# A change to a kernel

A Trainium2 kernel in raw Bass. Each change is traced through the code before it is run; then its result is given, and at the end why.

## The inputs

From the reference program:

~~~python
D_MODEL = 2048
BATCH = 1
SEQ = 512
DEPTH = 2
GRID_W = 64
CTX_LEN = 256
HEAD_DIM = 128
N_Q_HEADS = 12
N_KV_HEADS = 4
GQA_GROUP = N_Q_HEADS // N_KV_HEADS
WINDOW = 128
BLOCK = WINDOW
ATTN_WIDTH = N_Q_HEADS * HEAD_DIM
KV_WIDTH = N_KV_HEADS * HEAD_DIM
FOURIER_WIDTH = D_MODEL - ATTN_WIDTH
FOURIER_GROUPS = 4
FOURIER_GROUP_DIM = FOURIER_WIDTH // FOURIER_GROUPS
MIX0_WIDTH = ATTN_WIDTH + FOURIER_WIDTH
SPLIT0 = (ATTN_WIDTH, ATTN_WIDTH + KV_WIDTH, ATTN_WIDTH + 2 * KV_WIDTH,
          ATTN_WIDTH + 2 * KV_WIDTH + FOURIER_WIDTH)
IN0_WIDTH = ATTN_WIDTH + 2 * KV_WIDTH + FOURIER_WIDTH + MIX0_WIDTH
POOL_WINDOWS = (2, 4, 8, 16)
POOL_GROUPS = len(POOL_WINDOWS)
POOL_WIDTH = D_MODEL
POOL_GROUP_DIM = POOL_WIDTH // POOL_GROUPS
IN1_WIDTH = 2 * POOL_WIDTH
ROPE_BASE = 10000.0
ROPE_PAIRS_PER_AXIS = HEAD_DIM // 4
RMS_EPS = 1e-6
kernel_name = "hybrid_swa_fourier_pool_prefix_dit"
_drawn_inputs = setup_inputs
def setup_inputs(seed: int = 0) -> dict:
    key = jax.random.key(seed)
    ks = jax.random.split(key, 20)
    D = D_MODEL
    nrm = jax.random.normal
    f32 = jnp.float32
    return {
        "x": nrm(ks[0], (BATCH, SEQ, D), f32),
        "c": nrm(ks[1], (BATCH, D), f32),
        "ctx": nrm(ks[2], (BATCH, CTX_LEN, D), f32),
        "c_ctx": nrm(ks[3], (D,), f32),
        "l0_norm": 1.0 + 0.1 * nrm(ks[4], (D,), f32),
        "l0_w_mod": nrm(ks[5], (D, 3 * D), f32) * (0.5 * D ** -0.5),
        "l0_b_mod": 0.02 * nrm(ks[6], (3 * D,), f32),
        "l0_w_in": nrm(ks[7], (D, IN0_WIDTH), f32) * D ** -0.5,
        "l0_sink": nrm(ks[8], (N_Q_HEADS,), f32),
        "l0_w_f": nrm(ks[9], (FOURIER_GROUPS, FOURIER_GROUP_DIM, FOURIER_GROUP_DIM), f32) * FOURIER_GROUP_DIM ** -0.5,
        "l0_w_out": nrm(ks[10], (MIX0_WIDTH, D), f32) * MIX0_WIDTH ** -0.5,
        "l1_norm": 1.0 + 0.1 * nrm(ks[11], (D,), f32),
        "l1_w_mod": nrm(ks[12], (D, 3 * D), f32) * (0.5 * D ** -0.5),
        "l1_b_mod": 0.02 * nrm(ks[13], (3 * D,), f32),
        "l1_w_in": nrm(ks[14], (D, IN1_WIDTH), f32) * D ** -0.5,
        "l1_w_grp": nrm(ks[15], (POOL_GROUPS, POOL_GROUP_DIM, POOL_GROUP_DIM), f32) * POOL_GROUP_DIM ** -0.5,
        "l1_scale": 1.0 + 0.1 * nrm(ks[16], (POOL_WIDTH,), f32),
        "l1_w_out": nrm(ks[17], (POOL_WIDTH, D), f32) * POOL_WIDTH ** -0.5,
        "final_norm": 1.0 + 0.1 * nrm(ks[18], (D,), f32),
    }
def setup_inputs(seed=0):
    import zlib
    import numpy as np
    out = dict(_drawn_inputs(seed))
    spreads = {}
    factors = {'ctx': 4.68,
     'l0_norm': 4.558,
     'l0_b_mod': 7.149,
     'l0_sink': 8.0,
     'l1_b_mod': 4.23,
     'l1_scale': 15.145,
     'l1_norm': 3.361}
    for name, (base, spread) in spreads.items():
        noise = np.random.default_rng([zlib.crc32(name.encode()), seed]).standard_normal(out[name].shape)
        drawn = base * np.exp(spread * noise) if base else spread * noise
        out[name] = __import__('jax').numpy.asarray(drawn.astype(out[name].dtype))
    for name, factor in factors.items():
        out[name] = (out[name] * factor).astype(out[name].dtype)
    return out
~~~

## The kernel

This version passes the check below. Parts that the changes do not touch are left out, as marked.

~~~python
from contextlib import ExitStack
import numpy as np
import concourse.bass as bass
from concourse import mybir
P = 128
D = 2048
SEQ = 512
CTX = 256
KT = D // P
GROUP = 4
QUADRANT = P // 4
COLS = GROUP * P
HALVES = KT // 2
HEADS, KV_HEADS = 12, 4
GQA = HEADS // KV_HEADS
BLOCKS = SEQ // P
CTX_TILES = CTX // P
STEPS = BLOCKS * GQA
# ... lines 19 to 25 left out
RAW_SLOTS = 4
# ... lines 27 to 31 left out
BATCH_SLOTS = 4
# ... lines 33 to 61 left out
    def __init__(self, eng, sem):
        self.eng, self.sem, self.base, self.n = eng, sem, 0, 0
    def link(self, ins):
        self.n += 1
        ins.then_inc(self.sem, 1)
        self.eng.wait_ge(self.sem, self.base + self.n)
def block_tiles(n):
    return max(n - 1, 0), min(n + 2, BLOCKS)
def key_tiles(k):
    first, end = block_tiles(k // GQA)
    return end - first + CTX_TILES
def score_width(k):
    return key_tiles(k) * P + 1
SLOTS = 16
UNIT_SLOTS = (2, 4, 6, 8, 10, 12, 13)
QUERY_SLOTS = (2, 5, 8)
PAIR_SLOTS = (4, 7, 10, 13)
# ... lines 79 to 86 stand in the diff
LATE_BANKS = [(0, 0, 6), (0, 1, 7), (1, 0, 0), (1, 1, 1), (2, 0, 2), (3, 0, 3), (2, 1, 4), (3, 1, 5)]
HALVED = HALVES - 3
OUTPUTS_BESIDE = (0, 2, 5, 6)
TURNED_EARLY = 1
MIXER_SLOT, FFT_SLOT = 5, 1
def opening_steps(start, counts, steady, total):
    at, steps = 0, []
    for k in range(BATCHES + 2):
        n = counts[k - start] if 0 <= k - start < len(counts) else steady * (k >= start)
        end = {BATCHES: total - GROUP, BATCHES + 1: total}.get(k, at + n)
        steps.append(range(at, end))
        at = end
    return steps
KEY_STEPS = opening_steps(3, (2, 1, 1, 0, 0, 1, 1, 1, 1) + (0, 2) * 10, 0, GROUP * HALVES)
CONTEXT_STEPS = opening_steps(7, (4, 0, 0, 0, 2) + (0, 2) * 10, 0, GROUP * HALVES)
SUM_X_STEP, SUM_C_STEP = 1, 5
AWAKE_STEP, AWAKE_PRODUCTS = 3, 5
CONTEXT_SLOTS = 4
BY_TILES = 2
SPLIT_ORDER = [(p, v) for p in range(PAIRS) for v in range(2)]
def split_at(p, v):
    return 2 * SPLIT_ORDER.index((p, v))
# ... lines 109 to 117 left out
def build(nc, mod0, weights, modb, cond_in, xT, ctxT, vectors, wf, final_in, ident_in, masks_in, rope_in, dft_tok_in,
          dft_ch_in, edges_in, outT, turn_scratch, inverse_scratch, row_scratch):
    with ExitStack() as whole:
        def sb(name, shape, dt, scope=whole):
            return scope.enter_context(nc.sbuf_tensor(name, shape, dt))
        def sem(name):
            return whole.enter_context(nc.semaphore(name))
# ... lines 125 to 144 left out
        cond_row = sb("cond_row", [P, D], F32)
# ... lines 146 to 148 left out
        tok_stat = sb("tok_stat", [P, 2, BLOCKS], F32)
        kv_cols = 2 * (SEQ + CTX) * KV_HEADS + 2 * SEQ
        with ExitStack() as s:
# ... lines 152 to 163 left out
            with ExitStack() as z:
                pt_hi = sb("pt_hi", [P, 5, GQA * P], F32R, z)
                pt_lo = sb("pt_lo", [P, 5, GQA * P], F32R, z)
                q_hi = sb("q_hi", [P, 2, GQA, P], F32R, z)
                q_lo = sb("q_lo", [P, 2, GQA, P], F32R, z)
                k_hi = sb("k_hi", [P, SEQ + CTX], F32R, z)
                k_lo = sb("k_lo", [P, SEQ + CTX], F32R, z)
                v_hi = sb("v_hi", [P, BLOCKS + CTX_TILES, P], F32R, z)
                v_lo = sb("v_lo", [P, BLOCKS + CTX_TILES, P], F32R, z)
                rowsum = sb("rowsum", [P, 2, GQA], F32, z)
                inverse = sb("inverse", [P, 2, GQA], F32, z)
            with ExitStack() as z:
                pooled = sb("pooled", [P, KT, SEQ], F32, z)
        with ExitStack() as s:
            p_hi = sb("p_hi", [P, GROUP, SEQ], F32R, s)
            p_lo = sb("p_lo", [P, GROUP, SEQ], F32R, s)
            ubuf = sb("ubuf", [P, GROUP, WIDE], F32, s)
            rstd = sb("rstd", [P, SEQ], F32, s)
        def kv_part(at, shape):
            n = int(np.prod(shape))
            view = kvmem[:, at:at + n]
            return view if len(shape) == 1 else view.rearrange("p (a b) -> p a b", a=shape[0])
        k_keys, k_values, k_kc, k_vc, k_rope, _ = starts(*[n * KV_HEADS for n in (SEQ, SEQ, CTX, CTX)], 2 * SEQ)
        keys = kv_part(k_keys, [KV_HEADS, SEQ])
        values = kv_part(k_values, [BLOCKS, KV_HEADS * P])
        keys_c = kv_part(k_kc, [KV_HEADS, CTX])
        values_c = kv_part(k_vc, [CTX_TILES, KV_HEADS * P])
        probs_cols = 5 * P + 1
        probs = [kv_part(k_rope, [probs_cols]), tmp[:].rearrange("p a n -> p (a n)")[:, 0:probs_cols]]
# ... lines 193 to 200 stand in the diff
        rstd_c = kv_part(k_kc + SEQ, [CTX])
        sum_c = kv_part(k_kc + SEQ, [2 * CTX])
        mod_turned = kvmem[:, k_vc:k_vc + P]
        cond_cols = kv_part(k_vc + COLS, [KT, 32])
        last_hi, last_lo = ([t[:, 0:2], t[:, 2:4]] for t in (p_hi, p_lo))
        ssum, ssum_hi, ssum_lo = ubuf[:, 0, 0:SEQ], p_hi[:, 0], p_lo[:, 0]
        ps = whole.enter_context(nc.psum_tensor("ps", [P, 8, 512], F32))
        ps_flat = ps[:].rearrange("p b n -> p (b n)")
        ROW_BANKS, TOK_BANK, ROOT_BANK = (6, 7), 4, 5
        halves = (slice(0, HALF), slice(HALF, SEQ))
        half_banks = [[ps[:, BANKS[B_O1 + 3][m], half] for m in range(GROUP)] for half in halves]
        half_blocks = ((0, 1), (2, 3))
        finals = pooled[:].rearrange("p a n -> p (a n)")[:, 0:KT * HALF].rearrange("p (t n) -> p t n", t=KT)
        late_finals = pooled[:].rearrange("p a n -> p (a n)")[:, KT * HALF:].rearrange("p (b g n) -> p b g n", b=2, g=GROUP)
        final_rows = cond_row[:, 0:COLS]
        renormed = [ubuf[:, m, 0:SEQ] for m in range(GROUP)]
        row_tanh = tmp[:].rearrange("p a n -> p (a n)")[:, 0:D // 2]
        mod_units = [raw[:, j] for j in range(RAW_SLOTS)] + [
            t.rearrange("p (a n) -> p a n", a=2) for t in (modchunk[:, 0], modchunk[:, 1], cond_row[:, 0:D // 2], cond_row[:, D // 2:D])]
        last_squares = [tmp[:, 0, 0:SEQ], tmp[:, 1, 0:SEQ], scratch[:], ubuf[:, 1, 0:SEQ]]
        eye = ubuf[:, 3, 0:P]
# ... lines 222 to 229 stand in the diff
        batch_landed = [sem(f"batch_landed{i}") for i in range(4)]
        first_key_landed, key_landed = sem("first_key_landed"), sem("key_landed")
        x_landed = [sem(f"x_landed{i}") for i in range(4)]
        res_landed = sem("res_landed")
        ctx_landed, vec_landed, rope_landed = sem("ctx_landed"), sem("vec_landed"), sem("rope_landed")
        fft_landed, attn_landed, stored = sem("fft_landed"), sem("attn_landed"), sem("stored")
        ones_ready, own = sem("ones_ready"), sem("own")
        cond_tanh, cond_ready = sem("cond_tanh"), sem("cond_ready")
        mod_used, mod0_ready, tokens_summed = sem("mod_used"), sem("mod0_ready"), sem("tokens_summed")
        sinks_ready, sink_placed, masking_begun = sem("sinks_ready"), sem("sink_placed"), sem("masking_begun")
        acc_step, modv_ready = sem("acc_step"), sem("modv_ready")
        cond_row_landed, cond_row_tanh = sem("cond_row_landed"), sem("cond_row_tanh")
        cond_row_ready = sem("cond_row_ready")
        squared, sq_summed, sq_added = sem("squared"), sem("sq_summed"), sem("sq_added")
        ctx_added, ctx_root_ready = sem("ctx_added"), sem("ctx_root_ready")
        ctx_root_spread, ctx_eye_landed = sem("ctx_root_spread"), sem("ctx_eye_landed")
        ssum_hi_ready, ssum_lo_ready = sem("ssum_hi_ready"), sem("ssum_lo_ready")
        ssum_done, var_ready, rstd_ready = sem("ssum_done"), sem("var_ready"), sem("rstd_ready")
        hi_ready, lo_ready, weights_used = sem("hi_ready"), sem("lo_ready"), sem("weights_used")
        tile_ready, split_hi, split_done = sem("tile_ready"), sem("split_hi"), sem("split_done")
        bank_done, bank_free = sem("bank_done"), sem("bank_free")
        cbank_done, cbank_free = sem("cbank_done"), sem("cbank_free")
        roped = sem("roped")
        mixer_done, mixer_ready = sem("mixer_done"), sem("mixer_ready")
        ft_done, ft_ready, fft_done, fft_free = sem("ft_done"), sem("ft_ready"), sem("fft_done"), sem("fft_free")
        fold_ready, odd_ready = sem("fold_ready"), sem("odd_ready")
        swapped, swap_begun, piece_hi, piece_ready = sem("swapped"), sem("swap_begun"), sem("piece_hi"), sem("piece_ready")
# ... lines 257 to 263 stand in the diff
        row_stored, row_back = sem("row_stored"), sem("row_back")
        pt_hi_ready, pt_ready, pv_done, y_done = sem("pt_hi_ready"), sem("pt_ready"), sem("pv_done"), sem("y_done")
        tanh_done = sem("tanh_done")
        ubuf_free = sem("ubuf_free")
        p_hi_ready, p_ready, p_used = sem("p_hi_ready"), sem("p_ready"), sem("p_used")
        grp_free = sem("grp_free")
        gain_ready = sem("gain_ready")
        tok_summed, tok_ready, root_ready = sem("tok_summed"), sem("tok_ready"), sem("root_ready")
        root_spread, eye_landed = sem("root_spread"), sem("eye_landed")
        half_added = sem("half_added")
        gained, out_ready = sem("gained"), sem("out_ready")
        late_turned, late_scaled, final_landed = sem("late_turned"), sem("late_scaled"), sem("final_landed")
        def context_square(j):
            slot = (j - 1) % CONTEXT_SLOTS
            return (tmp, rope)[slot // 2][:, slot % 2, 0:2 * CTX] if j else sum_c
        ctx_eye = pooled[:, 4, 0:P]
        block = whole.enter_context(nc.Block())
        @block.sync
        def _(sp):
            def load(src, slot):
                sp.dma_start(raw[:, slot].rearrange("p a n -> p (a n)"), src).then_inc(raw_landed[slot], 16)
            def load_batch(k):
                for r in range(2):
                    slot = 2 * (k % BATCH_SLOTS) + r
                    landed = raw_landed[slot] if slot < RAW_SLOTS else batch_landed[slot - RAW_SLOTS]
                    sp.dma_start(mod_units[slot].rearrange("p a n -> p (a n)"), mod0[2 * k + r]).then_inc(landed, 16)
            for q in range(4):
                sp.dma_start(main[:, 4 * q:4 * q + 4].rearrange("p t n -> p (t n)"), xT[q]).then_inc(x_landed[q], 16)
            for k in range(BATCHES):
                if k >= BATCH_SLOTS:
                    sp.wait_ge(mod_used, k + 1 - BATCH_SLOTS)
                load_batch(k)
                if k % GROUP == GROUP - 1 and k < BY_TILES * GROUP:
                    u = k // GROUP
                    if u:
                        sp.wait_ge(lo_ready, u)
                    sp.dma_start(key_raw.rearrange("p a n -> p (a n)"), weights[u]).then_inc(first_key_landed, 16)
                if k == GROUP - 1:
                    sp.dma_start(ctx_t.rearrange("p t n -> p (t n)"), ctxT).then_inc(ctx_landed, 16)
                    sp.dma_start(ctx_eye, ident_in).then_inc(ctx_eye_landed, 16)
            for j in range(RAW_SLOTS):
                sp.wait_ge(mod_used, BATCHES - 3 + j // 2)
                load(weights[HALVES + j], j)
            def load_units(first, end):
                with sp.Fori(first, end) as q:
                    for j in range(RAW_SLOTS):
                        sp.wait_ge(lo_ready, q * RAW_SLOTS + (HALVES + j + 1 - RAW_SLOTS))
                        load(weights[q * RAW_SLOTS + (HALVES + j)], j)
# ... lines 312 to 331 stand in the diff
                sp.dma_start(inverse_scratch[b % 2], inverse[:, b % 2]).then_inc(inverse_written[b % 2], 16)
            def fetch_inverse(i, n):
                b = i * BLOCKS + n
                sp.wait_ge(inverse_written[b % 2], 16 * (b // 2 + 1))
                if b >= 2:
                    sp.wait_ge(y_done, b - 1)
                sp.dma_start(inverse_rows[b % 2], inverse_scratch[b % 2:b % 2 + 1].rearrange("o q j -> o (q j)").broadcast_to([P, GQA * P])
                             ).then_inc(inverse_landed[b % 2], 16)
            before_heads = G_Z * HALVES + 6
            load_units(1, (before_heads - HALVES) // RAW_SLOTS)
            for u in range(before_heads // RAW_SLOTS * RAW_SLOTS, before_heads):
                load_unit(u)
            sp.wait_ge(acc_step, M_O * HALVES)
            for i in range(KV_HEADS):
# ... lines 346 to 361 stand in the diff
            after_heads = G_O * HALVES + 6
            for u in range(after_heads, after_heads + 2):
                load_unit(u)
            load_units(after_heads // RAW_SLOTS - 1, (G_END - 1) * HALVES // RAW_SLOTS)
            for t in range(0, KT, 2):
                sp.wait_ge(out_ready, t + 2)
                sp.dma_start(outT[0, t // 2], finals[:, t:t + 2].rearrange("p t n -> p (t n)")).then_inc(stored, 16)
            for j, (g, b, _) in enumerate(LATE_BANKS):
                if j % 2 == 0:
                    sp.wait_ge(late_scaled, j // 2 + 1)
                else:
                    sp.wait_ge(out_ready, KT + j // 2 + 1)
                sp.dma_start(outT[1, b * GROUP + g], late_finals[:, b, g]).then_inc(stored, 16)
            sp.wait_ge(stored, 16 * (KT // 2 + len(LATE_BANKS)))
        @block.gpsimd
        def _(pool):
            def load(src, slot):
                pool.dma_start(modchunk[:, slot], src).then_inc(chunk_landed[slot], 16)
# ... lines 380 to 384 left out
                load_keys(u)
            pool.dma_start(rope[:], rope_in).then_inc(rope_landed, 16)
            pool.wait_ge(mod_used, BATCHES)
            pool.dma_start(cond_row[:], cond_in).then_inc(cond_row_landed, 16)
            pool.wait_ge(lo_ready, HALVES)
            pool.wait_ge(split_done, H_MIX0)
            pool.dma_start(edges, edges_in).then_inc(attn_landed, 16)
            pool.dma_start(masks[:].rearrange("p a n -> p (a n)"), masks_in).then_inc(attn_landed, 16)
            for j in range(2):
                load(modb[j], j)
            def load_chunks(first, end):
                with pool.Fori(first, end) as q:
                    for j in range(2):
                        pool.wait_ge(acc_step, q * 2 + (j - 1))
                        load(modb[q * 2 + j], j)
            pool.wait_ge(cond_row_ready, 2)
# ... lines 401 to 409 stand in the diff
        @block.scalar
        def _(act):
            def hi(n, j, grp=0, free=True):
                if isinstance(n, int) and n == G_K and j < HALVES:
                    landed, first = (first_key_landed, 0) if j < BY_TILES else (key_landed, BY_TILES)
                    act.wait_ge(landed, (j + 1 - first) * 16)
                    src = key_raw
                else:
                    act.wait_ge(raw_landed[j % RAW_SLOTS], (n * 2 + (j // RAW_SLOTS - 1 + RAW_LANDINGS)) * 16)
                    src = raw[:, j % RAW_SLOTS]
                if grp is None:
                    act.wait_ge(p_used, 2 * (j - 2) + 2)
                elif free and j <= HALVES:
                    act.wait_ge(weights_used, (n - grp) * (HALVES - 1) + (j - 1))
                last = isinstance(n, int) and n == G_END - 1 and HALVES - 2 <= j < HALVES
                nc.scalar.copy(last_hi[j - HALVES] if last else w_hi[:, j % 2], src).then_inc(hi_ready, 1)
# ... lines 426 to 439 left out
            def split(index, x, dst, bias=None):
                act.wait_ge(tile_ready, index + 1 - (KT if index >= H_L1 else 0))
                if bias is None:
                    ins = nc.scalar.copy(dst, x)
# ... lines 444 to 446 left out
            def group(n, b, evac=None, ctx_banks=None, side=None, grp=0, begun=False):
# ... lines 448 to 452 left out
                if evac:
                    for m in range(GROUP):
                        act.wait_ge(bank_done, b * GROUP + m + 1)
                        nc.scalar.copy(evac(m), ps[:, BANKS[b][m]]).then_inc(bank_free, 1)
# ... lines 457 to 484 left out
            nc.scalar.copy(rstd_c, ps[:, 5, 0:CTX]).then_inc(rstd_ready, 1)
# ... lines 486 to 493 left out
            for k in range(2):
# ... lines 495 to 499 left out
                nc.scalar.activation(row_tanh, cond_row[:, half], ACT.Tanh, scale=0.5).then_inc(cond_row_tanh, 1)
# ... lines 501 to 522 left out
            def keys_and_first_queries(i):
                piece(k_hi[:, 0:SEQ], keys[:, i])
                piece(k_hi[:, SEQ:], keys_c[:, i])
                piece(q_hi[:, 0], main[:, i * GQA + FG:(i + 1) * GQA + FG, 0:P])
            for m in range(GROUP):
                act.wait_ge(bank_done, m + 1)
                nc.scalar.copy(keys[:, m], ps[:, BANKS[B_K][m]]).then_inc(bank_free, 1)
# ... lines 530 to 535 left out
            def copy_mixers(s):
                if s == MIXER_SLOT:
                    for g in range(FG):
                        act.wait_ge(mixer_done, 2 * (g // 2) + 2)
                        nc.scalar.copy(mixer[:, g], ps[:, 4 + g // 2, (g % 2) * 2 * P:(g % 2 + 1) * 2 * P]
                                       ).then_inc(mixer_ready, 1)
            group(G_F, B_F, lambda m: main[:, m], side=copy_mixers)
            def fourier_beside(s):
                g, f = s - FFT_SLOT, s - FFT_SLOT - 1
                if 0 <= g < FG:
# ... lines 546 to 548 left out
                    nc.scalar.copy(half_ft[:, g % 2].rearrange("p t n -> p (t n)"),
                                   ps_flat[:, 0:FT_TILES * P]).then_inc(ft_ready, 1)
                if 0 <= f < FG:
# ... lines 552 to 555 left out
                    nc.scalar.copy(main[:, f, 0:HALF + 1:HALF], out[:, 0:QUARTER + 1:QUARTER])
                    nc.scalar.copy(tmp[:, f % 2, 0:SEQ - S_ODD], out[:, S_ODD:]).then_inc(odd_ready, 1)
# ... lines 558 to 572 left out
                    act.wait_ge(bank_free, b * GROUP + (m + 1))
                    act.wait_ge(sq_added, added + (m + 1))
                    nc.scalar.activation(tmp[:, m % 2, 0:SEQ], main[:, t0 + m], ACT.Square).then_inc(squared, 1)
            def reload_x(q):
                act.wait_ge(split_done, H_MIX0 + 4 * q + 4)
                act.dma_start(main[:, 4 * q:4 * q + 4].rearrange("p t n -> p (t n)"), xT[q]).then_inc(res_landed, 16)
            def place_sink(i, k):
                width, g = score_width(k), i * STEPS + k
                if g >= 2:
                    act.wait_ge(turned, g - 1)
                nc.scalar.copy(probs[k % 2][:, width - 1:width],
                               vec[:, i * GQA + V_SINK + k % GQA:i * GQA + V_SINK + k % GQA + 1]).then_inc(sink_placed, 1)
            def exponent(i, k):
                width, b = score_width(k), i * BLOCKS + k // GQA
                act.wait_ge(negmax_ready, i * STEPS + (k + 1))
                nc.scalar.activation(probs[k % 2][:, 0:width], probs[k % 2][:, 0:width], ACT.Exp,
                                     bias=stat[:, 1, k % 2:k % 2 + 1], scale=-1.0,
# ... lines 590 to 599 stand in the diff
                    if k == slot:
                        begin_swap(tile, tile)
                        swap_rows(main[:, tile], scratch, range(0, P // 2, 32))
                    elif k == slot + 1:
                        swap_rows(main[:, tile], scratch, range(P // 2, P, 32)).then_inc(swapped, 1)
            def attention(i):
                first, last = i == 0, i == KV_HEADS - 1
                for k in range(SLOTS):
                    if k == 1:
                        if not first:
                            act.wait_ge(pv_done, i * BLOCKS)
                        piece(v_hi[:, 0:BLOCKS], values[:, :, i * P:(i + 1) * P])
                        piece(v_hi[:, BLOCKS:], values_c[:, :, i * P:(i + 1) * P])
                    if k in QUERY_SLOTS:
                        n = QUERY_SLOTS.index(k) + 1
                        if n >= 2:
                            act.wait_ge(scores_done, i * STEPS + GQA * (n - 1))
                        piece(q_hi[:, n % 2], main[:, i * GQA + FG:(i + 1) * GQA + FG, n * P:(n + 1) * P])
                    if k < STEPS and (k or first):
                        exponent(i, k)
                    if k < STEPS - 1:
# ... lines 621 to 628 stand in the diff
                        for t in (2 * PAIR_SLOTS.index(k), 2 * PAIR_SLOTS.index(k) + 1):
                            split(H_MIX0 + t, main[:, t], h_hi[:, t])
                    if last and k == 9:
                        reload_x(0)
                    if k == NEXT_KEYS and not last:
                        act.wait_ge(scores_done, (i + 1) * STEPS)
                        if i:
                            act.wait_ge(roped, 3 * GROUP + 2 * i)
                        keys_and_first_queries(i + 1)
                        place_sink(i + 1, 0)
                    if k == NEXT_SCORES and not last:
                        act.wait_ge(turned, (i + 1) * STEPS)
                        tanh_bank(i + B_Z, i * GROUP + T_MIX0, 0)
                        exponent(i + 1, 0)
                if last:
                    reload_x(1)
                    act.wait_ge(bank_done, (B_Z + GROUP) * GROUP)
                    hi(i + G_Z, HALVES + 1)
                    act.wait_ge(turned, (i + 1) * STEPS)
# ... lines 648 to 656 left out
            for i in range(KV_HEADS):
# ... lines 658 to 680 left out
            def pooled_hi(g, kt):
# ... lines 682 to 684 left out
                nc.scalar.copy(p_hi[:, kt], pooled[:, GROUP * g + kt]).then_inc(p_hi_ready, 1)
# ... lines 686 to 688 left out
            def root_beside(s):
                if s == 0:
                    act.wait_ge(sq_added, SUM_1)
                    nc.scalar.copy(ssum_hi, ssum).then_inc(ssum_hi_ready, 1)
# ... lines 693 to 774 left out
        def _(dve):
# ... lines 776 to 784 left out
            def job(cg, j):
                half = j % 2
                dve.wait_ge(chunk_landed[half], (cg * GROUP + (j // 2 + 1)) * 16)
                nc.vector.tensor_tensor_reduce(
                    out=modchunk[:, half], in0=modchunk[:, half], in1=cond_row[:, half * (D // 2):(half + 1) * (D // 2)],
# ... lines 790 to 843 left out
            def split(index, x, hi_part, dst, shift=None):
                dve.wait_ge(split_hi, index + 1)
# ... lines 846 to 877 left out
            def add_squares(index, added, tiles=range(GROUP)):
                for m in tiles:
                    dve.wait_ge(squared, index + (m + 1))
# ... lines 881 to 909 left out
            def modulation(p):
# ... lines 911 to 913 left out
                turned = mod_turned.rearrange("p (a t q) -> p a t q", a=2, q=QUADRANT)[:, :, :, 0:2]
# ... lines 915 to 956 left out
            for k in range(2):
                half = slice(k * (D // 2), (k + 1) * (D // 2))
                dve.wait_ge(cond_row_tanh, k + 1)
                nc.vector.scalar_tensor_tensor(out=cond_row[:, half], in0=row_tanh, scalar=1.0,
                                               in1=cond_row[:, half], op0=ALU.add,
# ... lines 962 to 1011 left out
            def keys_and_first_queries(i):
                piece(i * PIECES + 1, k_lo[:, 0:SEQ], keys[:, i], k_hi[:, 0:SEQ])
                piece(i * PIECES + 2, k_lo[:, SEQ:], keys_c[:, i], k_hi[:, SEQ:])
                piece(i * PIECES + 3, q_lo[:, 0], main[:, i * GQA + FG:(i + 1) * GQA + FG, 0:P], q_hi[:, 0])
# ... lines 1016 to 1020 left out
            def maximum(i, k):
                par, last, n = k % 2, score_width(k) - 1, k // GQA
                masked, raw_scores = probs[par][:, 0:last], ps_flat[:, S_END - last:S_END]
                if n < BLOCKS - 1:
# ... lines 1025 to 1028 left out
                dve.wait_ge(scores_done, i * STEPS + (k + 1))
                dve.wait_ge(sink_placed, i * STEPS + (k + 1))
                dve.sem_inc(masking_begun, 1)
                nc.vector.tensor_tensor_reduce(
                    out=masked, in0=raw_scores, in1=mask, scale=-SCALE, scalar=probs[par][:, last:last + 1],
                    op0=ALU.add, op1=ALU.min, accum_out=stat[:, 1, par:par + 1]).then_inc(negmax_ready, 1)
            def turn_blocks(i, k):
                g, cols = i * STEPS + k, key_tiles(k) * P
                dve.wait_ge(exp_done, g + 1)
                if g >= 2:
                    dve.wait_ge(written[g % 2], 16 * (g // 2))
                nc.vector.transpose(blocks_out[g % 2][:, 0:cols].rearrange("p (j t c) -> p j t c", j=4, c=QUADRANT),
                                    probs[k % 2][:, 0:cols].rearrange("p (t j c) -> p j t c", j=4, c=QUADRANT)).then_inc(turned, 1)
            def invert_sums(i, n):
                b = i * BLOCKS + n
                if b >= 2:
                    dve.wait_ge(inverse_written[b % 2], 16 * (b // 2))
# ... lines 1046 to 1052 stand in the diff
                dve.wait_ge(pv_done, b + 1)
                dve.wait_ge(inverse_landed[b % 2], 16 * (b // 2 + 1))
                nc.vector.tensor_tensor(main[:, i * GQA + FG:(i + 1) * GQA + FG, n * P:(n + 1) * P],
                                        ps[:, 7, P:512].rearrange("p (j q) -> p j q", j=GQA),
                                        inverse_rows[b % 2].rearrange("p (q j) -> p j q", j=GQA), ALU.mult).then_inc(y_done, 1)
            def attention(i):
                first, last = i == 0, i == KV_HEADS - 1
                for k in range(SLOTS):
                    if k < STEPS and (k or first):
                        maximum(i, k)
                    if k in QUERY_SLOTS:
                        n = QUERY_SLOTS.index(k) + 1
                        piece(i * PIECES + (5 + n), q_lo[:, n % 2],
# ... lines 1066 to 1074 stand in the diff
                    if k < STEPS and (k or first):
                        turn_blocks(i, k)
                    if k < STEPS and k % GQA == GQA - 1:
                        invert_sums(i, k // GQA)
                    if k in UNIT_SLOTS:
                        lo(i + G_Z, UNIT_SLOTS.index(k) + 2)
                    if k in BLOCK_SLOTS:
                        block_out(i, BLOCK_SLOTS.index(k))
                    if last and k in PAIR_SLOTS:
                        for t in (2 * PAIR_SLOTS.index(k), 2 * PAIR_SLOTS.index(k) + 1):
                            split(H_MIX0 + t, main[:, t], h_hi[:, t], h_lo[:, t])
                    if i < 2:
                        for x, slot in enumerate(SWAP_SLOTS):
                            tile = 3 * GROUP + 2 * i + x
                            for turn in {slot + 2: (0,), slot + 3: (1, 2)}.get(k, ()):
                                rotate_part(tile, main[:, tile], scratch[:], turn)
                    if k == NEXT_KEYS and not last:
                        keys_and_first_queries(i + 1)
                    if k == NEXT_SCORES and not last:
                        dve.wait_ge(y_done, i * BLOCKS + (BLOCKS - 1))
# ... lines 1095 to 1097 left out
                dve.wait_ge(y_done, (i + 1) * BLOCKS)
# ... lines 1099 to 1108 left out
            for i in range(KV_HEADS):
# ... lines 1110 to 1242 left out
            def half_variance(h):
                dve.wait_ge(tok_summed, h + 1)
                cols = slice(2 * h, 2 * h + 2)
                chain.link(nc.vector.tensor_scalar(tok_stat[:, 0, cols], ps[:, TOK_BANK, cols], 1.0 / D, EPS,
                                                   ALU.mult, ALU.add))
                nc.vector.reciprocal(tok_stat[:, 1, cols], tok_stat[:, 0, cols]).then_inc(tok_ready, 1)
# ... lines 1249 to 1300 left out
        def _(pe):
# ... lines 1302 to 1307 left out
            def unit_bank(s, m, bank):
                for r in range(2):
                    kt, cols = 2 * s + r, slice(m * P, (m + 1) * P)
                    ins = three(ps[:, bank], w_hi[:, s % 2, r, cols], w_lo[:, s % 2, r, cols],
                                h_hi[:, kt], h_lo[:, kt], kt == 0, kt == KT - 1)
                return ins
            def context_bank(s, m):
                for r in range(2):
                    kt, cols = 2 * s + r, slice(m * P, (m + 1) * P)
                    ins = three(ps[:, 4 + m // 2, (m % 2) * CTX:(m % 2 + 1) * CTX], w_hi[:, s % 2, r, cols],
                                w_lo[:, s % 2, r, cols], hc_hi[:, kt], hc_lo[:, kt], kt == 0 and m % 2 == 0, kt == KT - 1)
# ... lines 1319 to 1333 left out
            def group(n, b, split_base=None, beside=None, outputs=False):
                for s in range(HALVES):
                    if split_base is not None:
                        pe.wait_ge(split_done, split_base + 2 * s + 2)
                    if s == 0:
                        pe.wait_ge(bank_free, (b - 1) * GROUP)
                        if outputs:
                            pe.wait_ge(negmax_ready, KV_HEADS * STEPS)
                    for m in range(GROUP):
                        if outputs and s == 0 and m == GROUP - 1:
                            pe.wait_ge(y_done, KV_HEADS * BLOCKS)
# ... lines 1345 to 1363 left out
            def modulate(k):
# ... lines 1365 to 1367 left out
                for j in range(GROUP):
                    slot = 2 * (k % BATCH_SLOTS) + j // 2
                    if j % 2 == 0:
                        landed = raw_landed[slot] if slot < RAW_SLOTS else batch_landed[slot - RAW_SLOTS]
                        pe.wait_ge(landed, (k // BATCH_SLOTS + 1) * 16)
                    kt = GROUP * b + j
                    for i in range(0, P, QUADRANT):
                        ins = mm(ps[i:i + QUADRANT, ROW_BANKS[p % 2], 0:P], cond_cols[:, kt],
                                 mod_units[slot][:, j % 2, GROUP * i:GROUP * i + P], kt == 0, kt == KT - 1)
# ... lines 1377 to 1380 left out
            def unit_part(u, r, half):
                for m in (2 * half, 2 * half + 1):
                    cols = slice(m * P, (m + 1) * P)
                    three(ps[:, BANKS[B_K][m]], w_hi[:, u, r, cols], w_lo[:, u, r, cols],
                          h_hi[:, 2 * u + r], h_lo[:, 2 * u + r], u == 0 and r == 0, False)
            def key_chunk(index):
                u, m = divmod(index, GROUP)
                if m == 0:
                    pe.wait_ge(lo_ready, u + 1)
                if index == 0:
# ... lines 1391 to 1401 left out
            def context_chunk(index):
                u, m = divmod(index, GROUP)
                if m == 0:
                    pe.wait_ge(split_done, split_at(u, 1) + 2)
                if index == 0:
# ... lines 1407 to 1414 left out
            for k, (key_part, context_part) in enumerate(zip(KEY_STEPS, CONTEXT_STEPS)):
# ... lines 1416 to 1425 left out
                for index in key_part:
                    key_chunk(index)
                for index in context_part:
                    context_chunk(index)
# ... lines 1430 to 1485 left out
            def scores(i, k):
                n, j = divmod(k, GQA)
# ... lines 1488 to 1490 left out
                if i * STEPS + k:
                    pe.wait_ge(negmax_ready, i * STEPS + k)
# ... lines 1493 to 1496 left out
            def attend(i, n):
                first, end = block_tiles(n)
                tiles = list(range(first, end)) + [BLOCKS, BLOCKS + 1]
                pe.wait_ge(pt_ready, i * STEPS + GQA * (n + 1))
                if i * BLOCKS + n:
                    pe.wait_ge(y_done, i * BLOCKS + n)
                if n == 0:
                    pe.wait_ge(piece_ready, i * PIECES + 5)
                for c, t in enumerate(tiles):
                    ins = three(ps[:, 7, P:512], v_hi[:, t], v_lo[:, t], pt_hi[:, c], pt_lo[:, c], c == 0,
                                c == len(tiles) - 1)
                ins.then_inc(pv_done, 1)
            def attention(i, first=False):
# ... lines 1510 to 1521 left out
                for k, count in enumerate(BANK_STEPS):
                    if k < STEPS and (k or first):
                        scores(i, k)
                    if k == NEXT_SCORES and i + 1 < KV_HEADS:
# ... lines 1526 to 1529 left out
                    if k in BLOCK_SLOTS:
                        attend(i, BLOCK_SLOTS.index(k))
                    filler(count - 1 if first and k == 0 else count)
            for i in range(KV_HEADS):
# ... lines 1534 to 1546 left out
            for g in range(GROUP):
                for kt in range(GROUP):
# ... lines 1549 to 1555 left out
                    for m in range(GROUP):
                        cols = slice(m * P, (m + 1) * P)
                        ins = three(ps[:, POOL_BANKS[g][m]], w_hi[:, s % 2, kt % 2, cols], w_lo[:, s % 2, kt % 2, cols],
# ... lines 1559 to 1566 left out
            def token_sums(squares, blocks, start=False):
                for b in blocks:
                    ins = mm(ps[:, TOK_BANK, b:b + 1], squares[:, b * P:(b + 1) * P], ones[:, 0:1], start and b == 0, False)
                return ins
            def half_unit(h, s, m):
# ... lines 1572 to 1574 left out
                for r in range(2):
                    kt, cols = 2 * s + r, slice(m * P, (m + 1) * P)
                    ins = three(half_banks[h][m], high[:, r, cols], low[:, r, cols], h_hi[:, kt, halves[h]],
# ... lines 1578 to 1607 left out
            for m in range(GROUP):
                for s in range(HALVED, HALVES):
                    half_unit(0, s, m)
                if m == GROUP - 2:
                    pe.wait_ge(bank_free, (B_O1 + 3) * GROUP)
                    pe.wait_ge(sq_added, SUM_END)
                    token_sums(ssum, range(BLOCKS), start=True)
# ... lines 1615 to 1653 left out
    before, same, after = np.where(k >= q, 0.0, MASKED), np.zeros((P, P)), np.where(k <= q, 0.0, MASKED)
# ... lines 1655 to 1679 left out
def layouts(x, c, ctx, c_ctx, l0_norm, l0_w_mod, l0_b_mod, l0_w_in, l0_sink, l0_w_f, l0_w_out,
# ... lines 1681 to 1695 left out
    pairs = [pair.reshape(GROUP, GROUP, QUADRANT).transpose(1, 0, 2).reshape(-1) for pair in pairs]
# ... lines 1697 to 1700 left out
    return {
        "mod0": np.concatenate([stream(l0_w_mod[:, pair], [0]) for pair in pairs]),
        "weights": np.concatenate([in0, out0, in1, grp, gate1, out1]),
        "modb": np.concatenate([rows(l0_w_mod[:, 2 * D:]), rows(l1_w_mod[:, scale_first])]),
        "cond": np.broadcast_to(c[0], (P, D)),
        "xT": x[0].T.reshape(4, 4, P, SEQ).transpose(0, 2, 1, 3).reshape(4, P, 4 * SEQ),
        "ctxT": ctx[0].T.reshape(KT, P, CTX).transpose(1, 0, 2).reshape(P, KT * CTX),
        "vectors": vectors, "wf": l0_w_f, "final": np.broadcast_to(final_norm[GAINED_TILES * P:], (P, D - GAINED_TILES * P)),
    }
def kernel(**inputs):
    import concourse.bacc as bacc
    from concourse.bass_utils import run_bass_kernel_spmd
    nc = bacc.Bacc("TRN2", target_bir_lowering=False, num_devices=1,
                   dynamic_dma_scratch_size=4096)
    arrays, args = {}, []
    for name, a in {**layouts(**{k: np.asarray(v) for k, v in inputs.items()}), **constants()}.items():
# ... lines 1717 to 1723 stand in the diff
    result = run_bass_kernel_spmd(nc, [arrays], core_ids=[0]).results[0]["out"]
    early, late = np.asarray(result)
    early = early.reshape(KT // 2, P, 2, HALF).transpose(3, 0, 2, 1).reshape(HALF, D)
    late = late.reshape(2, GROUP, P, COLS).transpose(0, 2, 1, 3).reshape(HALF, D)
    return np.ascontiguousarray(np.concatenate([early, late]))[None]
~~~

## The check

Each version is built for the chip and then run in the instruction-level simulator with its race detector on. The run must end, and the outputs must be finite and agree with the reference within bounds. A version can fail by a data race, a semaphore race, a deadlock, NaN or inf, wrong values, a read of memory that it has not written, or a refusal by the build. The simulator fills memory that was never written with NaN and refuses most reads of bytes that still belong to an earlier tile. The race detector takes semaphore waits and drains, with what follows from them, as order. Queue order serves between TensorE's matmuls and transposes, except in the row-tile case below; on another engine it does not order a compute instruction's write after an earlier compute instruction's read, whatever the distance. It also counts as data races, when nothing orders them, two engines on one PSUM bank and 32-partition quadrant, reads included; two matmuls from different row tiles of one tiling mode into one bank and quadrant; and two Pool instructions in which different Q7 cores both read or both write the same 16 partitions, the cores being counted from each operand's start partition. A wait on an engine's compute instruction covers its earlier compute instructions. Most reads of SBUF or PSUM bytes last written under another tensor's name are refused, padding included.

## Change 1, to the kernel above

~~~diff
--- before.py
+++ after.py
@@ -79,8 +79,8 @@
 BANK_STEPS = (2,) * 11 + (3, 3, 2, 2, 0)
 assert sum(BANK_STEPS) == GROUP * HALVES and len(BANK_STEPS) == SLOTS
 BLOCK_SLOTS = (6, 9, 12, 15)
-TURN_LAG = 3
-TURN_SLOTS = 3
+HIGH_SLOTS = (4, 7, 10, 13)
+LOW_SLOTS = (5, 8, 11, 14)
 NEXT_KEYS, NEXT_SCORES = 12, 14
 SWAP_SLOTS = (1, 7)
 GAINED_TILES = 3 * GROUP
@@ -193,8 +193,7 @@
         chunk_flat = modchunk[:].rearrange("p a n -> p (a n)")
         most = 5 * P
         blocks_out = [cond_row[:, 0:most], cond_row[:, most:2 * most]]
-        blocks_in = [cond_row[:, 2 * most:3 * most], chunk_flat[:, 0:most], chunk_flat[:, most:2 * most]]
-        inverse_rows = [chunk_flat[:, 2 * most + b * GQA * P:2 * most + (b + 1) * GQA * P] for b in range(2)]
+        inverse_rows = [cond_row[:, 2 * most + b * GQA * P:2 * most + (b + 1) * GQA * P] for b in range(2)]
         key_raw = kv_part(k_rope, [2, COLS])
         ctx_t = kv_part(k_keys, [KT, CTX])
         rstd_x = kv_part(k_kc, [SEQ])
@@ -222,8 +221,10 @@
         def turned_tiles(k, dst):
             tiles, j = key_tiles(k), k % GQA
             return dst[:, 0:tiles, j * P:(j + 1) * P].rearrange("p t (a c) -> p t a c", c=QUADRANT)
-        def landed_tiles(i, k):
-            return blocks_in[(i * STEPS + k) % TURN_SLOTS][:, 0:key_tiles(k) * P].rearrange("p (a t c) -> p t a c", a=4, c=QUADRANT)
+        def landed_tiles(k):
+            run = key_tiles(k) * QUADRANT
+            landed = chunk_flat[:, 0:4 * GQA * run].rearrange("p (a x) -> p a x", a=4)
+            return landed[:, :, k % GQA * run:(k % GQA + 1) * run].rearrange("p a (t c) -> p t a c", c=QUADRANT)
         S_END = 6 * 512 - 256
         raw_landed = [sem(f"raw_landed{i}") for i in range(RAW_SLOTS)]
         chunk_landed = [sem(f"chunk_landed{i}") for i in range(2)]
@@ -257,7 +258,7 @@
         scores_done, negmax_ready = sem("scores_done"), sem("negmax_ready")
         exp_done, turned = sem("exp_done"), sem("turned")
         written = [sem(f"written{i}") for i in range(2)]
-        pt_landed = [sem(f"pt_landed{i}") for i in range(TURN_SLOTS)]
+        pt_landed = sem("pt_landed")
         inverse_ready = sem("inverse_ready")
         inverse_written = [sem(f"inverse_written{i}") for i in range(2)]
         inverse_landed = [sem(f"inverse_landed{i}") for i in range(2)]
@@ -312,20 +313,23 @@
             def load_unit(u):
                 sp.wait_ge(lo_ready, u + 1 - RAW_SLOTS)
                 load(weights[u], u % RAW_SLOTS)
+            def scratch_block(n, i):
+                run = key_tiles(n * GQA) * QUADRANT
+                return turn_scratch[(i * BLOCKS + n) % 2, 0:P * 4 * GQA * run].rearrange("(p j h x) -> p j h x", j=4, h=GQA, x=run)
             def store_blocks(i, k):
-                g, cols = i * STEPS + k, key_tiles(k) * P
+                g, run = i * STEPS + k, key_tiles(k) * QUADRANT
                 sp.wait_ge(turned, g + 1)
-                sp.dma_start(turn_scratch[g % 4, :, 0:cols], blocks_out[g % 2][:, 0:cols]).then_inc(written[g % 2], 16)
-            def fetch_blocks(i, k):
-                g, cols = i * STEPS + k, key_tiles(k) * P
-                run, slot = cols // 4, g % TURN_SLOTS
-                sp.wait_ge(written[g % 2], 16 * (g // 2 + 1))
-                if g >= TURN_SLOTS:
-                    sp.wait_ge(pt_ready, g + 1 - TURN_SLOTS)
+                sp.dma_start(scratch_block(k // GQA, i)[:, :, k % GQA],
+                             blocks_out[g % 2][:, 0:4 * run].rearrange("p (j x) -> p j x", j=4)).then_inc(written[g % 2], 16)
+            def fetch_blocks(i, n):
+                b, run = i * BLOCKS + n, key_tiles(n * GQA) * QUADRANT
+                for parity in range(2):
+                    sp.wait_ge(written[parity], 16 * ((GQA * (b + 1) + 1 - parity) // 2))
+                if b:
+                    sp.wait_ge(pt_ready, b * GQA)
                 for j in range(4):
-                    sp.dma_start(blocks_in[slot][j * QUADRANT:(j + 1) * QUADRANT, 0:cols].rearrange("c (a x) -> c a x", a=4),
-                                 turn_scratch[g % 4, :, j * run:(j + 1) * run].rearrange("(a c) x -> c a x", a=4)
-                                 ).then_inc(pt_landed[slot], 16)
+                    sp.dma_start(chunk_flat[j * QUADRANT:(j + 1) * QUADRANT, 0:4 * GQA * run].rearrange("c (a x) -> c a x", a=4),
+                                 scratch_block(n, i)[:, j].rearrange("(a c) h x -> c a (h x)", a=4)).then_inc(pt_landed, 16)
             def store_inverse(i, n):
                 b = i * BLOCKS + n
                 sp.wait_ge(inverse_ready, b + 1)
@@ -346,16 +350,13 @@
                 for k in range(SLOTS):
                     if k < STEPS and (k or i == 0):
                         store_blocks(i, k)
-                    if 1 <= k <= STEPS and (k > 1 or i == 0):
-                        fetch_blocks(i, k - 1)
                     if k < STEPS and k % GQA == GQA - 1:
                         store_inverse(i, k // GQA)
+                        fetch_blocks(i, k // GQA)
                     if 3 <= k <= STEPS and k % GQA == 0:
                         fetch_inverse(i, k // GQA - 1)
                     if k == NEXT_SCORES and i + 1 < KV_HEADS:
                         store_blocks(i + 1, 0)
-                    if k == NEXT_SCORES + 1 and i + 1 < KV_HEADS:
-                        fetch_blocks(i + 1, 0)
                     if k in UNIT_SLOTS:
                         load_unit((G_Z + i) * HALVES + UNIT_SLOTS.index(k) + 6)
                 load_unit((G_Z + i) * HALVES + HALVES + 5)
@@ -401,9 +402,8 @@
             pool.dma_start(row_scratch, cond_row[0:1]).then_inc(row_stored, 16)
             load_chunks(1, M_O * HALVES // 2)
             pool.wait_ge(row_stored, 16)
-            pool.wait_ge(pt_ready, KV_HEADS * STEPS)
+            pool.wait_ge(y_done, KV_HEADS * BLOCKS)
             pool.dma_start(cond_row[:], row_scratch.broadcast_to([P, D])).then_inc(row_back, 16)
-            pool.wait_ge(y_done, KV_HEADS * BLOCKS)
             load_chunks(M_O * HALVES // 2, M_END * HALVES // 2)
             pool.wait_ge(acc_step, M_END * HALVES)
             pool.dma_start(final_rows, final_in).then_inc(final_landed, 16)
@@ -590,10 +590,11 @@
                                      accum_out=rowsum[:, b % 2, k % GQA:k % GQA + 1]).then_inc(exp_done, 1)
             def turned_hi(i, k):
                 g = i * STEPS + k
-                act.wait_ge(pt_landed[g % TURN_SLOTS], 64 * (g // TURN_SLOTS + 1))
-                if k % GQA == 0 and g:
-                    act.wait_ge(pv_done, g // GQA)
-                nc.scalar.copy(turned_tiles(k, pt_hi), landed_tiles(i, k)).then_inc(pt_hi_ready, 1)
+                if k % GQA == 0:
+                    act.wait_ge(pt_landed, 64 * (g // GQA + 1))
+                    if g:
+                        act.wait_ge(pv_done, g // GQA)
+                nc.scalar.copy(turned_tiles(k, pt_hi), landed_tiles(k)).then_inc(pt_hi_ready, 1)
             def last_swap(i, k):
                 for x, slot in enumerate(SWAP_SLOTS):
                     tile = 3 * GROUP + 2 * i + x
@@ -621,8 +622,9 @@
                         place_sink(i, k + 1)
                     if k in UNIT_SLOTS:
                         hi(i + G_Z, UNIT_SLOTS.index(k) + 2)
-                    if TURN_LAG <= k < STEPS + TURN_LAG:
-                        turned_hi(i, k - TURN_LAG)
+                    if k in HIGH_SLOTS:
+                        for j in range(GQA):
+                            turned_hi(i, HIGH_SLOTS.index(k) * GQA + j)
                     if i < 2:
                         last_swap(i, k)
                     if last and k in PAIR_SLOTS:
@@ -1046,7 +1048,7 @@
                 nc.vector.reciprocal(inverse[:, b % 2], rowsum[:, b % 2]).then_inc(inverse_ready, 1)
             def turned_lo(i, k):
                 dve.wait_ge(pt_hi_ready, i * STEPS + (k + 1))
-                nc.vector.tensor_tensor(turned_tiles(k, pt_lo), landed_tiles(i, k), turned_tiles(k, pt_hi).bitcast(F32),
+                nc.vector.tensor_tensor(turned_tiles(k, pt_lo), landed_tiles(k), turned_tiles(k, pt_hi).bitcast(F32),
                                         ALU.subtract).then_inc(pt_ready, 1)
             def block_out(i, n):
                 b = i * BLOCKS + n
@@ -1066,9 +1068,9 @@
                               main[:, i * GQA + FG:(i + 1) * GQA + FG, n * P:(n + 1) * P], q_hi[:, n % 2])
                     if k == NEXT_SCORES and not last:
                         maximum(i + 1, 0)
-                    if k > TURN_LAG:
-                        for n in {NEXT_SCORES: (STEPS - 2, STEPS - 1), NEXT_SCORES + 1: ()}.get(k, (k - TURN_LAG - 1,)):
-                            turned_lo(i, n)
+                    if k in LOW_SLOTS:
+                        for j in range(GQA):
+                            turned_lo(i, LOW_SLOTS.index(k) * GQA + j)
                     if k == 1:
                         piece(i * PIECES + 4, v_lo[:, 0:BLOCKS], values[:, :, i * P:(i + 1) * P], v_hi[:, 0:BLOCKS])
                         piece(i * PIECES + 5, v_lo[:, BLOCKS:], values_c[:, :, i * P:(i + 1) * P], v_hi[:, BLOCKS:])
@@ -1717,7 +1719,7 @@
         arrays[f"in_{name}"] = np.ascontiguousarray(a)
         args.append(nc.dram_tensor(f"in_{name}", a.shape, mybir.dt.from_np(a.dtype), kind="ExternalInput").ap())
     out = nc.dram_tensor("out", (2, KT // 2, P, SEQ), F32, kind="ExternalOutput").ap()
-    blocks = nc.dram_tensor("blocks", (4, P, 5 * P), F32, kind="Internal").ap()
+    blocks = nc.dram_tensor("blocks", (2, P * 5 * P * GQA), F32, kind="Internal").ap()
     inverses = nc.dram_tensor("inverses", (2, P, GQA), F32, kind="Internal").ap()
     row = nc.dram_tensor("row", (1, D), F32, kind="Internal").ap()
     build(nc, *args, out, blocks, inverses, row)
~~~

### Trace

1. The hunks, in order.
 - Constants: `TURN_LAG` and `TURN_SLOTS` go. `HIGH_SLOTS` (4,7,10,13) and `LOW_SLOTS` (5,8,11,14) come in.
 - Buffers: `blocks_in` goes; `inverse_rows` moves from modchunk to cond_row columns 1280 to 2048.
 - `landed_tiles(k)` is now a per-block view of modchunk.
 - `pt_landed`: three semaphores become one.
 - SP: stores go into a per-block DRAM layout; four fetches per block of three heads; fetch placed at k%3==2, after `store_inverse`.
 - Pool: `row_back` now waits on y_done 16 instead of pt_ready.
 - ACT and DVE: `turned_hi` and `turned_lo` run in groups of three.
 - DRAM `blocks` becomes (2, 245760).

2. Sizes. `block_tiles` gives 2, 3, 3, 2 local tiles, so `key_tiles` is 4, 5, 5, 4 and run is 128 or 160. `4 * GQA * run` is at most 1920. modchunk holds two 1024-column units (`mod_units` splits each into 2 by 512), so 2048 columns: it fits. `inverse_rows` ends at 1280 + 2*384 = 2048 = D. A scratch half needs 128*4*3*160 = 245760 and has `P * 5 * P * GQA` = 245760. All are in bounds.

3. Is the data placed properly? The DVE transpose leaves `blocks_out[32a+c', j, t, q] = probs[32a+q, t, j, c']`. The store puts it at (p=32a+c', j, h, x=(t,q)). Fetch j reads `[:, j]` as "(a c) h x -> c a (h x)"; h has stride run and x stride 1, so they merge into 3*run. The destination is [32, 4, 3*run] on partitions 32j onward, so partition 32j+c' holds (a, h, t, q). `landed_tiles` slices h by `k % GQA * run`, which parses as (k%3)*run, and views it as "p t a c"; `turned_tiles` has the same order. Both sides are [128, tiles, 4, 32]. The values are the former ones. The fetch destination reaches its partitions through dim 0 only, as the Trainium skill's page on SBUF requires.

4. Can a fetch read unwritten DRAM? It reads `P*4*GQA*run` elements, which the three stores of the block cover exactly. It waits on `written[parity]` for `16 * ((GQA*(b+1)+1-parity)//2)`. b=0: 3 stores, 2 even and 1 odd. b=4: 15 stores, 8 and 7. b=15: 48, 24 and 24. Those equal the counts of g below 3(b+1). Can a later store fill in for an unfinished one? Store g follows `turned` g+1, and `turn_blocks` g waited for `written[g%2]` at 16*(g//2), all earlier stores of that parity. One per semaphore is in flight, so the count is exact.

5. Is a scratch half overwritten while being fetched? Block b+2 reuses block b's half. SP issues fetch b+1 before the first store of block b+2: within a head the fetch is at k=3n+2 and the store at 3n+3 or later; across heads `store_blocks(i+1, 0)` is at k=14, after the k=11 fetch. Fetch b+1 waited for `pt_ready` at 3(b+1), which implies block b was landed and consumed. SP's wait orders it.

6. The modchunk landing area now has one slot. Fetch b waits `pt_ready >= 3b`. `turned_lo` increments it after waiting on `pt_hi_ready`, so both readers of block b-1 are finished. For b=0, SP waits `acc_step` at `M_O * HALVES`, when the chunks loaded by `load_chunks(1, M_O * HALVES // 2)` have been used. Closed for both first use and reuse.

7. `pt_landed`: four DMAs add 64 per block; ACT waits 64*(b+1) at the first head of a block. Could partial completions of two blocks mix, the hazard the Trainium skill's page on DMA describes for in-flight DMAs on one semaphore? Fetch b+1 is issued only after `pt_ready` 3(b+1), hence after ACT's wait for block b. Only the four of one block are ever together, and the wait is for their full total. The two later heads have no wait, but follow ACT's wait. No race.

8. `pt_hi` and `pt_lo` overwrite: ACT waits `pv_done` b before the first head; DVE's `turned_lo` waits `pt_hi_ready`, which follows that. PE finished with both.

9. `inverse_rows` in cond_row. Columns 1280 to 2048 do not meet `blocks_out`. First writes follow SP's `acc_step` wait, so the jobs' reads of cond_row are done. Pool's `row_scratch` DMA also reads partition 0 of the whole row: what orders it? SP reaches `fetch_inverse` after `turned`, so it inherits any order DVE has before its own writes to columns 0 to 1280 of that row; the DVE line with that wait, if any, is among lines left out. The old slot 0 of `blocks_in` covered 1280 to 1920 on SP too, so the order needed is not new in kind. Reuse: `y_done >= b-1` covers the DVE read of b-2.

10. The removed `pt_ready` wait on Pool. `row_back` overwrites cond_row after `y_done` 16. `block_out` reads the last `inverse_rows` and increments y_done itself. It follows `pv_done`, and PE waited on `pt_ready`, so the `blocks_out` stores have landed too. The later chunk loads had this wait already. No y_done producer in the printed lines needs `row_back`, so no cycle appears there.

11. Deadlock, first head.
 - SP k=2: store 2, inverse 0, fetch 0 need DVE slot 2.
 - ACT slot 4: `hi`, then `turned_hi` 0 to 2, wait for fetch 0.
 - DVE slot 5: query piece, `turned_lo` 0 to 2, then `turn_blocks` 5.
 - SP k=5: store 5, then fetch 1 waits pt_ready 3, given in DVE slot 5.
 - PE slot 6: attend 0 needs pt_ready 3. DVE slot 6 `block_out` needs the inverse, fetched at SP k=3.
 - ACT slot 7: fetch 1 and pv_done 1 (PE slot 6). DVE slot 8 gives pt_ready 6; SP k=8 fetches block 2.
 - PE slot 9, ACT slot 10, DVE slot 11, SP k=11 fetch 3 (pt_ready 9), PE slot 12, ACT slot 13 (pv_done 3).

12. The head change. DVE slot 14 runs `maximum(i+1, 0)`, before `turned_lo` 9 to 11. It needs PE's slot-14 scores, not attend 3, which is slot 15. `turned_lo` needs ACT slot 13, which precedes ACT's slot-14 `exponent`. Attend 3 then gets pt_ready 12. SP k=2 of head 1 needs pt_ready 12 for b=4: available. In the last head `reload_x(0)` at ACT slot 9 needs split_done through DVE slot 7, which depends on ACT slot 7 and the scores of PE slot 7. No cycle.

13. Do weight units stall? SP's `load_unit` at slot k waits for DVE's `lo` of slot k, and ACT's `hi` precedes `turned_hi` there. The SP stall at k=8 ends in DVE slot 8 before that slot's `lo`; units 8 and 9 are not needed by PE that soon. Closed.

14. Weighing: the riskiest new access is the single landing area being refilled under its readers; `sp.wait_ge(pt_ready, b * GQA)` closes it. The next is the move into cond_row, closed at the end by Pool's y_done wait, with its early order against the row store partly in unseen lines. No fault was found, so a pass is the forecast.

Verdict before the run: it passes the check (chance of passing: 85 in 100).

### Result

The version passed the check. It also gave the right result on a Trainium2 chip.

## Why change 1 passed

A near version failed with a data race:

~~~text
RaceCondition: Single-core race (core 0)
WRITE(cond_row) without proper synchronization with prior op WRITE(cond_row) that updates inverse_landed1 to 128, but this WRITE only waited on inverse_landed1 >= 112. Both are SDMA packets (numbered per (queue, engine) ring, over the whole run, in the order their producers registered them): prior is packets on HWDGE queue of SP (qSPDynamicHW) engines 0,1,2,3,4,5,6,7,8,9,10,11,12,13,14,15 (#290 on engine 0); current is packets on SWDGE queue 0 (qPoolDynamic) engines 0,1,2,3,4,5,6,7,8,9,10,11,12,13,14,15 (#67 on engine 0): different DMA queues, and nothing but a waited semaphore orders packets  [cut]
[cut]
~~~

From that version to this one:

~~~diff
--- before.py
+++ after.py
@@ -403,7 +403,6 @@
             load_chunks(1, M_O * HALVES // 2)
             pool.wait_ge(row_stored, 16)
-            pool.wait_ge(pt_ready, KV_HEADS * STEPS)
+            pool.wait_ge(y_done, KV_HEADS * BLOCKS)
             pool.dma_start(cond_row[:], row_scratch.broadcast_to([P, D])).then_inc(row_back, 16)
-            pool.wait_ge(y_done, KV_HEADS * BLOCKS)
             load_chunks(M_O * HALVES // 2, M_END * HALVES // 2)
             pool.wait_ge(acc_step, M_END * HALVES)
~~~

The weakest place is the reload of `cond_row`, because the change moves `inverse_rows` there, at columns 1280 to 2048. `pool.dma_start(cond_row[:], row_scratch.broadcast_to([P, D]))` overwrites the whole row. What keeps it right is `pool.wait_ge(y_done, KV_HEADS * BLOCKS)`, a wait for 16. The last `block_out`, b=15, waits for `inverse_landed[1]` at 16 * (15 // 2 + 1) = 128, reads `inverse_rows`, and only then raises `y_done` to 16.

The near version waited instead for `pt_ready` at 48. DVE gives that in slot 14 of the last head, after `block_out` of b=13 (slot 9) and b=14 (slot 12), but before that of b=15 (slot 15). The order so proved on the odd semaphore reaches 16 * 7 = 112. The message says just this: the write waited on 112, the earlier SP write brings 128, and they sit on different queues. Only a waited semaphore orders them, by the message; the Trainium skill's page on DMA agrees that nothing orders DMAs across engines but the completion count.

In the kernel before the change the `pt_ready` wait was enough, as `inverse_rows` lay in modchunk, whose `load_chunks` came after the `y_done` wait.

The trace in hindsight. Step 10 decided it: the last `block_out` reads the last `inverse_rows` and then increments `y_done`, so the Pool wait covers both that fetch and that read. Steps 3 to 8 recount correctly.

Step 6 rests on how left-out lines count `acc_step`, and step 9 says that the order between the row store and the first writes to `cond_row` lies partly in unseen lines. In step 13, "not needed by PE that soon" is a guess, since the filler is left out. The passing run settles the first two for the simulator, and for the third shows only that nothing deadlocked; the chip run gave right values, which by themselves do not prove the order on every schedule.

To carry over. When a buffer moves into memory that a later DMA overwrites whole, check that the DMA's wait covers the buffer's last write and last read, not just those of the previous tenants.
